# A change to a kernel

A Trainium2 kernel in Tile. Each change is traced through the code before it is run; then its result is given, and at the end why.

## The inputs

From the reference program:

~~~python
D_MODEL = 1024
BATCH = 1
SEQ = 512
DEPTH = 1
GDN_HEADS = 8
GDN_HEAD_DIM = 64
GDN_WIDTH = GDN_HEADS * GDN_HEAD_DIM
GDN_CONV = 4
GDN_CHUNK = 64
RWKV_HEADS = 8
RWKV_HEAD_DIM = 64
RWKV_WIDTH = RWKV_HEADS * RWKV_HEAD_DIM
DECAY_LORA = 64
ICLR_LORA = 64
GATE_LORA = 160
RWKV_COLS = 3 * RWKV_WIDTH + DECAY_LORA + ICLR_LORA + GATE_LORA
IN_SIZES = (3 * GDN_WIDTH, GDN_WIDTH, GDN_HEADS, GDN_HEADS, RWKV_COLS, D_MODEL, D_MODEL)
D_IN = 3 * GDN_WIDTH + GDN_WIDTH + 2 * GDN_HEADS + RWKV_COLS + 2 * D_MODEL
D_FF = 2816
FFN_CONV = 3
NORM_EPS = 1e-6
LNX_EPS = 64e-5
kernel_name = "hybrid_gdn_rwkv7_convglu_adaln"
_first_inputs = setup_inputs
_narrow_inputs = setup_inputs
~~~

The reference program's inputs, by name, type and shape:

~~~text
x: float32 [1, 512, 1024]
c: float32 [1, 1024]
w_ada: float32 [1, 1024, 6144]
b_ada: float32 [1, 6144]
norm1_w: float32 [1, 1024]
w_in: float32 [1, 1024, 5936]
conv_gdn: float32 [1, 4, 1536]
a_log: float32 [1, 8]
dt_bias: float32 [1, 8]
onorm_gdn: float32 [1, 64]
w_branch_gdn: float32 [1, 512, 1024]
mu_rwkv: float32 [1, 1824]
w0: float32 [1, 512]
w2: float32 [1, 64, 512]
a0: float32 [1, 512]
a2: float32 [1, 64, 512]
g2: float32 [1, 160, 512]
k_k: float32 [1, 512]
k_a: float32 [1, 512]
r_k: float32 [1, 8, 64]
lnx_w: float32 [1, 512]
lnx_b: float32 [1, 512]
w_branch_rwkv: float32 [1, 512, 1024]
w_out: float32 [1, 1024, 1024]
norm2_w: float32 [1, 1024]
w_ffn_in: float32 [1, 1024, 5632]
conv_ffn: float32 [1, 3, 2816]
w_ffn_out: float32 [1, 2816, 1024]
norm_f_w: float32 [1024]
~~~

## The kernel

This version passes the check below. Parts that the changes do not touch are left out, as marked.

~~~python
import math
from contextlib import ExitStack
import concourse.bass as bass
import concourse.tile as tile
from concourse import mybir
F32 = mybir.dt.float32
F32R = mybir.dt.float32r
AF = mybir.ActivationFunctionType
ALU = mybir.AluOpType
PSUM = bass.MemoryType.PSUM
DRAM = bass.MemoryType.DRAM
D = 1024
T = 512
KT = 8
DFF = 2816
NF = DFF // 128
C = 64
NC = T // C
EPS = 1e-6
LNX = 64e-5
H = T // 2
COLS = {}
# ... lines 23 to 28 left out
NCOLS = _n
CONS = {}
# ... lines 31 to 35 left out
NCONS = _n
T_LO3, T_GK, T_GQ, T_GV, T_LO1, T_LO2, T_RK, T_RR, T_RV, T_Z, T_GA, T_GB = (
    0, 1, 5, 9, 13, 14, 15, 19, 23, 27, 31, 39)
NT_IN = 47
def body(ctx, tc, io, out, tap=lambda name, ap: None):
    nc = tc.nc
    pe, act, dve, pool, sp = nc.tensor, nc.scalar, nc.vector, nc.gpsimd, nc.sync
    const = ctx.enter_context(tc.tile_pool(name="const", bufs=1))
    sl = ctx.enter_context(tc.tile_pool(name="sl", bufs=1))
    wp = ctx.enter_context(tc.tile_pool(name="wp", bufs=1))
    tp = ctx.enter_context(tc.tile_pool(name="tp", bufs=1))
    hp = ctx.enter_context(tc.tile_pool(name="hp", bufs=1))
    ps = ctx.enter_context(tc.tile_pool(name="ps", bufs=1, space=PSUM))
    dr = ctx.enter_context(tc.tile_pool(name="dr", bufs=1, space=DRAM))
    def slot(i, dtype=F32):
        return sl.tile([128, 2048], dtype, name=f"slot{i}", tag=f"slot{i}")
    def slot2(i, dtype=F32):
        return sl.tile([128, 4096], dtype, name=f"slotd{i}", tag=f"slotd{i}")
    def bank(tag, bufs):
        return ps.tile([128, 512], F32, name=f"ps_{tag}", tag=tag, bufs=bufs)
    mm = lambda: bank("mm", 2)
# ... lines 57 to 59 left out
    quarter = lambda t: [t[:, T * k:T * k + T] for k in range(4)]
    order = {"load": None, "ops": []}
    after = mybir.DependencyInfo(mybir.DependencyClass.NoSync, mybir.DependencyReason.DATA)
    def table(name, behind=()):
        i = act.preload_act_table_set(name)
        for o in order["ops"] + ([order["load"]] if order["load"] is not None else []) + list(behind):
            tc.add_manual_dep(i.ins, o.ins.name, after, reason="table order")
        order["load"], order["ops"] = i, []
    def fn(*a, **k):
        i = act.activation(*a, **k)
        tc.add_manual_dep(i.ins, order["load"].ins.name, after, reason="table order")
        order["ops"].append(i)
        return i
    SIG, EXP, SILU = "sigmoid_and_others", "natural_log_exp_and_others", "silu_and_others"
    def tmp(tag, bufs=2):
        return tp.tile([128, 512], F32, name=f"tmp_{tag}", tag=tag, bufs=bufs)
    xs = [slot(10), slot(11)]
    xT = lambda k: xs[k // 4][:, T * (k % 4):T * (k % 4) + T]
    cols = const.tile([128, NCOLS], F32, name="cols")
    cons = const.tile([128, NCONS], F32, name="cons")
    diag = slot2(1)[:, 0:D]
    sc_ = const.tile([128, KT], F32, name="sc")
    cc = const.tile([128, KT], F32, name="cc")
    one = const.tile([128, 128], F32, name="one")
# ... lines 84 to 87 left out
    def col(name, j=0, w=1):
        o = COLS[name][0] + j
        return cols[:, o:o + w]
    def con(name):
        o, w = CONS[name]
        return cons[:, o:o + w]
    ident, tri_gt, cumtri = (con(n) for n in ("ident", "tri_gt", "cumtri"))
    mask2 = con("mask2").rearrange("p (a t) -> p a t", a=2)
    tri_le, sel, ones_x = con("tri_le"), con("sel"), con("ones_x")
    kc = const.tile([128, 4], F32, name="kc")
    for j, v in enumerate((EPS, LNX)):
        pool.memset(kc[:, j:j + 1], v)
    pool.memset(one, 1.0)
    ones_r = const.tile([128, 128], F32R, name="ones_r")
    ones_bd = ones_r.bitcast(F32)
    for e in range(2):
        for f in range(2):
            pool.tensor_scalar(ones_r[64 * e:64 * e + 64, 64 * f:64 * f + 64],
                               one[64 * e:64 * e + 64, 64 * f:64 * f + 64], float(e == f), None, op0=ALU.mult)
    eps, lnx = kc[:, 0:1], kc[:, 1:2]
    def raw_tile():
        return wp.tile([128, 1024], F32, name="raw", tag="raw", bufs=2)
    def split(hi, lo, src, eng=dve, behind=()):
        i = act.copy(hi, src)
        for o in behind:
            tc.add_manual_dep(i.ins, o.ins.name, after, reason="place")
        j = eng.tensor_tensor(lo, src, hi.bitcast(F32), op=ALU.subtract)
        if behind:
            tc.add_manual_dep(j.ins, last["norm"].ins.name, after, reason="place")
    blocks = lambda a: [a[:, 128 * j:128 * j + 128] for j in range(a.shape[-1] // 128)]
    def weights(src, n, spare=None):
        raw = raw_tile()
        sp.dma_start(raw[:, :n], src)
        if spare is not None:
            parts = spare()
            for at, hi, lo in parts:
                split(hi, lo, raw[:, at:at + hi.shape[-1]])
            return [sum((blocks(q[i]) for q in parts), []) for i in (1, 2)]
        hi = wp.tile([128, 1024], F32R, name="whi", tag="whi", bufs=2)
        lo = wp.tile([128, 1024], F32R, name="wlo", tag="wlo", bufs=2)
        split(hi[:, :n], lo[:, :n], raw[:, :n])
        return blocks(hi), blocks(lo)
    def tmp_r(tag):
        return tp.tile([128, 512], F32R, name=f"tmp_{tag}", tag=tag, bufs=2)
    def block_sum(p, src, tag, eng=pool):
        hi, lo = tmp_r(tag), tmp_r("sp")
        split(hi, lo, src, eng)
        pe.matmul(p, ones_r, hi, start=True, stop=False)
        pe.matmul(p, ones_r, lo, start=False, stop=True)
    last = {"step": None, "hold": False, "gate": None, "norm": None}
    def step(*a, **k):
        last["step"] = pe.matmul(*a, **k)
    def mm3(p, w, j, x, start, stop):
        hi, lo = (a[j] for a in w)
        xh, xl = x
        i = pe.matmul(p, hi, xh, start=start, stop=False)
        if last["hold"]:
            tc.add_manual_dep(i.ins, last["step"].ins.name, after, reason="place")
        pe.matmul(p, hi, xl, start=False, stop=False)
        pe.matmul(p, lo, xh, start=False, stop=stop)
        return i
    mod = const.tile([128, 48], F32, name="mod")
    half = const.tile([128, 48], F32, name="half")
    A1 = const.tile([128, 8], F32, name="A1")
    A2 = const.tile([128, 8], F32, name="A2")
    def ada(j, w):
        sp.dma_start(w, io["w_ada"][j])
        i = dve.tensor_tensor_reduce(out=w, in0=w, in1=cond, scale=1.0, scalar=col("b_ada", j), op0=ALU.mult,
                                 op1=ALU.add, accum_out=mod[:, j:j + 1])
        if last["norm"] is not None:
            tc.add_manual_dep(i.ins, last["norm"].ins.name, after, reason="place")
    def ada_half(j, u):
        w = wp.tile([128, T], F32, name="wada", tag="wada")
        part = slice(T * u, T * u + T)
        sp.dma_start(w, io["w_ada"][j][:, part])
        i = dve.tensor_tensor_reduce(out=w, in0=w, in1=cond[:, part], scale=1.0,
                                 scalar=half[:, j:j + 1] if u else col("b_ada", j), op0=ALU.mult, op1=ALU.add,
                                 accum_out=(mod if u else half)[:, j:j + 1])
        if last["gate"] is not None:
            tc.add_manual_dep(i.ins, last["gate"].ins.name, after, reason="place")
            last["gate"] = None
    first_half = []
    ada_rest = [(j, u) for j in range(16, 48) for u in range(2)]
    queue, done = [], set()
    def product(label, src, xs_, evac, psum=mm, late=0, halves=False, spare=None):
        n = src.shape[-1] // 128
        pieces = [dict(src=src[:, 128 * k0:128 * min(k0 + 8, n)], k0=k0, n=min(8, n - k0), w=None, spare=spare if k0 == 16 else None)
                  for k0 in range(0, n, 8)]
        return dict(label=label, pieces=pieces, n=n, xs=xs_, evac=evac, psum=psum, late=late, halves=halves)
    def stream():
        while queue:
            it = queue.pop(0)
            for _ in range(min(it["late"], len(ada_rest))):
                ada_half(*ada_rest.pop(0))
            for i, q in enumerate(it["pieces"]):
                for a in (it["pieces"][i:] + [b for nx in queue[:2] for b in nx["pieces"]])[:2]:
                    if a["w"] is None:
                        a["w"] = weights(a["src"], a["n"] * 128, a["spare"])
                if it["halves"]:
                    continue
                if i == 0:
                    p = it["psum"]()
                for k in range(q["n"]):
                    at = q["k0"] + k
                    mm3(p, q["w"], k, it["xs"][at], at == 0, at == it["n"] - 1)
                    if at == it["n"] - 1:
                        it["evac"](p)
                        done.add(it["label"])
                    yield
            for u in range(2 if it["halves"] else 0):
                part = slice(H * u, H * u + H)
                p = it["psum"]()[:, 0:H]
                for q in it["pieces"]:
                    for k in range(q["n"]):
                        at = q["k0"] + k
                        mm3(p, q["w"], k, [x[:, part] for x in it["xs"][at]], at == 0, at == it["n"] - 1)
                        yield
                it["evac"](p, u, part)
                done.add(it["label"])
    def insert(items):
        at = 0
        while at < len(queue) and queue[at]["pieces"][0]["w"] is not None:
            at += 1
        queue[at:at] = items
    def prefetch():
        for it in queue[:2]:
            a = it["pieces"][0]
            a["w"] = weights(a["src"], a["n"] * 128)
    gen = [None]
    def fill(n=1):
        for _ in range(n):
            if gen[0] is None:
                if not queue:
                    return
                gen[0] = stream()
            try:
                next(gen[0])
            except StopIteration:
                gen[0] = None
    def need(*labels):
        while not all(l in done for l in labels):
            fill()
    def drain():
        while queue or gen[0] is not None:
            fill()
    def rstd_of(p, scale, dst, bias=eps):
        fn(dst, p, AF.Ln, bias=bias, scale=scale)
        return fn(dst, dst, AF.Exp, scale=-0.5)
    hh = [hp.tile([128, T], F32R, name=f"hh{k}", tag=f"hh{k}") for k in range(KT)]
    hl = [hp.tile([128, T], F32R, name=f"hl{k}", tag=f"hl{k}") for k in range(KT)]
    def norm_h(hi, lo, src, rstd, A, B):
        t = tmp("acc")[:, 0:src.shape[-1]]
        last["norm"] = dve.scalar_tensor_tensor(t, src, A, rstd, op0=ALU.mult, op1=ALU.mult)
        i = act.activation(hi, t, AF.Identity, bias=B)
        dve.scalar_tensor_tensor(lo, t, B, hi.bitcast(F32), op0=ALU.add, op1=ALU.subtract)
        return i
    def first_tiles(src, count, banks, xs_, ready, side, cut=False, behind=()):
        for k in range(KT):
            ready(k)
            raw = raw_tile()
            sp.dma_start(raw[:, :128 * count].rearrange("p (n j) -> p n j", n=count),
                         src[0:count].rearrange("n p j -> p n j")[:, :, k * 128:(k + 1) * 128])
            hi = wp.tile([128, 1024], F32R, name="whi", tag="whi", bufs=2)
            lo = wp.tile([128, 1024], F32R, name="wlo", tag="wlo", bufs=2)
            split(hi[:, :128 * count], lo[:, :128 * count], raw[:, :128 * count], side if k else dve, () if k else behind)
            if k == 0 and cut:
                begun = []
                for part in (slice(0, H), slice(H, T)):
                    for i in range(count):
                        m = mm3(banks[i][:, part], (blocks(hi), blocks(lo)), i, [x[:, part] for x in xs_[0]],
                                part.start == 0, False)
                        begun.append(m)
                        if i + count < len(begun):
                            tc.add_manual_dep(m.ins, begun[i].ins.name, after, reason="first in the bank")
                continue
            for i in range(count):
                mm3(banks[i], (blocks(hi), blocks(lo)), i, xs_[k], k == 0, k == KT - 1)
    cond = const.tile([128, D], F32, name="cond")
    table(EXP)
    fn(sc_, cc, AF.Exp, scale=-1.0)
    dve.tensor_scalar(sc_, sc_, 1.0, None, op0=ALU.add)
    dve.reciprocal(sc_, sc_)
    dve.tensor_tensor(sc_, sc_, cc, op=ALU.mult)
    pool.affine_select(out=diag.rearrange("p (k t) -> p k t", k=KT), in_=sc_.unsqueeze(2).broadcast_to([128, KT, 128]),
                       pattern=[[0, KT], [-1, 128]], base=0, channel_multiplier=1, compare_op=ALU.is_equal, fill=0.0)
    for u in range(2):
        p = pc()
        pe.matmul(p, one, diag[:, T * u:T * u + T], start=True, stop=True)
        act.copy(cond[:, T * u:T * u + T], p)
    total = tmp("rs")
    for k in range(KT):
        sq = total if k == 0 else tmp("sq")
        act.activation(sq, xT(k), AF.Square)
        if k > 0:
            dve.tensor_tensor(total, total, sq, op=ALU.add)
    p = pa()
    pe.matmul(p, one, total, start=True, stop=True)
    rstd = tmp("rs")
    whole = [rstd_of(p, 1.0 / D, rstd)]
    first_ps = [mm(), mm(), pa(), pa(), pc(), pc(), pc()]
    hx = list(zip(hh, hl))
    made = []
    def first_h(k):
        w = slot((2, 3, 8, 9, 12)[k]) if k < 5 else slot2((0, 2, 1)[k - 5])
        ada(8 + k, w[:, 0:D])
        ada(k, w[:, D:2 * D])
        dve.scalar_tensor_tensor(A1[:, k:k + 1], mod[:, 8 + k:9 + k], 1.0, col("norm1", k),
                                 op0=ALU.add, op1=ALU.mult)
        made.append(norm_h(hh[k], hl[k], xT(k), rstd, A1[:, k:k + 1], mod[:, k:k + 1]))
    first_tiles(io["w_in"], 7, first_ps, hx, first_h, pool, behind=whole)
    sp.dma_start(cons, io["cons"])
    def inproj(t, evac, psum=mm):
        queue.append(product(t, io["w_in"][t], hx, evac, psum, late=2 if t >= T_GB else 2 if t >= T_GA else 0 if t >= T_Z else 0))
    omu = const.tile([128, 15], F32, name="omu")
    pool.tensor_scalar(omu, cols[:, COLS["mu"][0]:COLS["mu"][0] + 15], -1.0, 1.0, op0=ALU.mult, op1=ALU.add)
    oka = const.tile([128, 4], F32, name="oka")
    pool.tensor_scalar(oka, col("k_a", 0, 4), -1.0, 1.0, op0=ALU.mult, op1=ALU.add)
    def conv(acc, p, w, taps):
        act.activation(acc, p, AF.Copy, scale=w[:, taps - 1:taps])
        for i in range(1, taps):
            dve.scalar_tensor_tensor(acc[:, i:], p[:, :T - i], w[:, taps - 1 - i:taps - i], acc[:, i:],
                                     op0=ALU.mult, op1=ALU.add)
    def token_shift(dst, p, mu, one_mu, n=128):
        act.activation(dst[:n], p[:n], AF.Copy, scale=one_mu[:n])
        dve.scalar_tensor_tensor(dst[:n, 1:], p[:n, :T - 1], mu[:n], dst[:n, 1:], op0=ALU.mult, op1=ALU.add)
    def spill(dst):
        def f(p):
            o = tmp("sp")
            act.copy(o, p)
            sp.dma_start(dst, o)
        return f
    kqs = slot2(0)
    kq = kqs.rearrange("p (a c t) -> p a c t", a=2, c=4)
    gv = ct4(slot(2))
    lora = ct4(slot(11))
    lo1, w2, a2, wt = lora[:, 0], lora[0:65, 1], lora[:, 2], lora[0:65, 3]
    sg2 = const.tile([128, T], F32, name="sg2")
    sg3 = const.tile([32, T], F32, name="sg3")
    sp.dma_start(w2, io["w2"])
    sp.dma_start(a2[64:128], io["a2"])
    pool.memset(wt[64:65], 1.0)
    def gkq(a, j, side=False):
        def f(p):
            acc, w = tmp("sg" if side else "acc"), col("conv_gdn", 4 * (4 * (1 - a) + j), 4)
            if side:
                act.activation(acc, p, AF.Copy, scale=w[:, 3:4])
                for i in range(1, 4):
                    t = tmp("sp")
                    act.activation(t[:, :T - i], p[:, :T - i], AF.Copy, scale=w[:, 3 - i:4 - i])
                    pool.tensor_tensor(acc[:, i:], acc[:, i:], t[:, :T - i], op=ALU.add)
            else:
                conv(acc, p, w, 4)
            fn(kq[:, a, j], acc, AF.Silu)
        return f
    inproj(T_GQ + 2, gkq(1, 2, True), pa)
    inproj(T_GQ + 3, gkq(1, 3))
    inproj(T_LO1, lambda p: token_shift(lo1, p, col("mu_lo", 0), omu[:, 12:13]))
    inproj(T_LO2, lambda p: token_shift(sg2, p, col("mu_lo", 1), omu[:, 13:14]))
    for j in range(4):
        inproj(T_GV + j, lambda p, j=j: conv(gv[:, j], p, col("conv_gdn", 4 * (8 + j), 4), 4))
    prefetch()
    table(SILU, made)
    p = first_ps[0]
    ba = tmp("rs")
    act.copy(ba[32:64], p[32:64])
    token_shift(sg3, p, col("mu_lo", 2), omu[:, 14:15], 32)
    for j in range(4):
        gkq(0, j)(first_ps[1 + j])
        if j < 2:
            gkq(1, j)(first_ps[5 + j])
    need(T_GQ + 3)
    p = pa()
    bav = p[:, 0:64].rearrange("p (c x) -> p c x", c=NC)
# ... lines 361 to 364 left out
    beta = const.tile([128, NC, 4], F32, name="beta")
    gl = const.tile([128, NC, 4], F32, name="gl")
    table(EXP)
    fn(beta, bav[:, :, 0:4], AF.Exp, scale=-1.0)
    dve.tensor_scalar(beta, beta, 1.0, None, op0=ALU.add)
    dve.reciprocal(beta, beta)
    sx = const.tile([128, NC, 4], F32, name="sx")
    s1 = const.tile([128, NC, 4], F32, name="s1")
    s2 = const.tile([128, NC, 4], F32, name="s2")
    s3 = const.tile([128, NC, 4], F32, name="s3")
    nea = const.tile([128, 4], F32, name="nea")
    bc = lambda a: a.unsqueeze(1).broadcast_to([128, NC, 4])
    dve.tensor_tensor(sx, bav[:, :, 4:8], bc(col("dt_bias", 0, 4)), op=ALU.add)
    act.activation(s1, sx, AF.Abs)
    fn(s1, s1, AF.Exp, scale=-1.0)
    dve.tensor_scalar(s2, s1, 1.0, None, op0=ALU.add)
    fn(s3, s2, AF.Ln)
    dve.tensor_scalar(s2, s2, -1.0, None, op0=ALU.add)
    dve.tensor_scalar(gl, s2, 0.0, None, op0=ALU.is_equal)
# ... lines 384 to 390 left out
    last["gate"] = dve.scalar_tensor_tensor(gl, s3, -1.0, bc(nea), op0=ALU.mult, op1=ALU.mult)
    def l2norm(dst, scale):
        sq = tmp("sq")
        pool.tensor_tensor(sq, dst, dst, op=ALU.mult)
        q = pa()
        pe.matmul(q, ones_bd, sq, start=True, stop=True)
        rs = tmp("rs")
        rstd_of(q, 1.0, rs)
        dve.scalar_tensor_tensor(dst, dst, scale, rs, op0=ALU.mult, op1=ALU.mult)
# ... lines 400 to 407 left out
    kdec = const.tile([128, NC, 4], F32, name="kdec")
# ... lines 409 to 430 left out
    def hs(e):
        return slice(64 * e, 64 * e + 64)
    def heads():
        for ct in range(4):
            for e in range(2):
                yield ct, e, hs(e)
    q4 = lambda a: a.rearrange("p (h k) -> p h k", h=4)
    def quads():
        for e in range(2):
            for b in range(2):
                i0 = (e * 2 + b) * 32
                r0 = 64 * e + 32 * b
                yield e, b, i0, slice(r0, r0 + 32)
    def solve(sv, name, work):
        lsc = dr.tile([128, 32, 32], F32, name=f"lsc_{name}")
        tsc = dr.tile([128, 32, 32], F32, name=f"tsc_{name}")
        usc = dr.tile([128, 32, 32], F32, name=f"usc_{name}")
# ... lines 448 to 455 left out
        pr = tp.tile([128, 1024], F32, name="pr", tag="pr")
# ... lines 457 to 475 left out
        for h in range(2):
            i_ = slice(16 * h, 16 * h + 16)
            p = pa().rearrange("p (i t) -> p i t", i=16)
            ht = tmp("sg").rearrange("p (i t) -> p i t", i=16)
            for i in range(16):
                for e in range(2):
# ... lines 482 to 485 left out
            for e in range(2):
                hi_r = slice(64 * e + 32, 64 * e + 64)
                act.copy(ht[hi_r], p[hi_r])
            p = pa().rearrange("p (i t) -> p i t", i=16)
            for i in range(16):
# ... lines 491 to 495 left out
            for e in range(2):
                lo_r = slice(64 * e, 64 * e + 32)
                act.mul(sv[lo_r, i_, 32:64], p[lo_r], -1.0)
    def to_natural(src, place, quiet=False):
        for b in range(4):
            p = pa().rearrange("p (h e k) -> p h e k", h=4, e=2)
            for ct in range(4):
                pe.transpose(p[:, ct].rearrange("p e k -> p (e k)"), src[:, ct, 128 * b:128 * b + 128], ident)
            for c in range(2):
                for e in range(2):
                    (act.copy if e == c or quiet else dve.tensor_copy)(place(e, 2 * b + c), p[hs(c), :, e, :])
            fill(1)
    cht = lambda a: a.rearrange("p (c h t) -> p c h t", c=NC, h=4)
    gs = slot2(2)
    ginv = cht(gs[:, 0:2048])
    ke, qe = kq[:, 0], kq[:, 1]
    qs = [qe, ct4(gs[:, 2048:4096])]
    for c in range(NC):
# ... lines 514 to 517 left out
        dve.tensor_tensor(ginv[:, c], p[:, :, 0], ee[:, c], op=ALU.mult)
        pool.tensor_tensor(qs[1][hs(1), :, tc_], qe[hs(1), :, tc_], eg[hs(1), :, tc_], op=ALU.mult)
        for e in range(2):
            q = hs(1 - e)
            dve.tensor_tensor(qs[e][q, :, tc_], p[q, :, 1], ee[q, c], op=ALU.mult)
    egl = const.tile([128, 4, NC], F32, name="egl")
    gsolve = solve(gs[:, 0:2048].rearrange("p (i t) -> p i t", i=32), "g", 10)
    next(gsolve)
    pool.tensor_copy(egl, eg.rearrange("p h (c t) -> p h c t", c=NC)[:, :, :, C - 1])
    gkn = slot(9).rearrange("p (c h k) -> p c h k", c=NC, h=4)
    to_natural(kq[:, 0], lambda e, c: gkn[hs(1 - e), c])
    for ct in range(4):
        dve.tensor_tensor(qe[hs(0), ct], qe[hs(0), ct], eg[hs(0), ct], op=ALU.mult)
        pool.tensor_tensor(kq[:, 0, ct], kq[:, 0, ct], eg[:, ct], op=ALU.mult)
    need(T_GV + 3)
    table(SILU)
    need(T_LO2)
    fn(wt[0:64], lo1[0:64], AF.Tanh)
    for j in range(4):
        fn(gv[:, j], gv[:, j], AF.Silu)
    gvn = slot(8).rearrange("p (c h k) -> p c h k", c=NC, h=4)
    to_natural(gv, lambda e, c: gvn[hs(1 - e), c])
    rv_, rk_ = ct4(slot(2)), ct4(slot(3))
    ar = slot2(1).rearrange("p (a c t) -> p a c t", a=2, c=4)
    rr_ = ar[:, 1]
    zsc = dr.tile([4, 128, T], F32, name="zsc")
    ysc = dr.tile([KT, 128, T], F32, name="ysc")
    asc = dr.tile([KT, 128, T], F32, name="asc")
    bsc = dr.tile([KT, 128, T], F32, name="bsc")
    xsc = dr.tile([KT, 128, T], F32, name="xsc")
    def shift_in(t, dst, m):
        inproj(t, lambda p: token_shift(dst, p, col("mu", m), omu[:, m:m + 1]))
    for j in range(4):
        shift_in(T_RK + j, rk_[:, j], 4 + j)
        shift_in(T_RR + j, rr_[:, j], j)
    for j in range(4):
        shift_in(T_RV + j, rv_[:, j], 8 + j)
    for j in range(4):
        inproj(T_Z + j, spill(zsc[j]))
    for n in range(KT):
        inproj(T_GA + n, spill(asc[n]))
    for n in range(KT):
        inproj(T_GB + n, spill(bsc[n]))
    lw = ct4(slot(12))
    fill(2)
    table(SIG)
    fn(sg2, sg2, AF.Sigmoid)
    fn(sg3, sg3, AF.Sigmoid)
    for b in range(4):
        p = pa()
        pe.matmul(p, wt[:, 128 * b:128 * b + 128], w2, start=True, stop=True)
        fn(lw[:, b], p, AF.Sigmoid)
        fill(1)
    for _ in gsolve:
        pass
    need(T_RR + 3)
    aa = ct4(slot(10))
    bonus = ct4(slot(11))
    pend = const.tile([128, 4, NC], F32, name="pend")
    ch = lambda a: a.rearrange("p (c t) -> p c t", c=NC)
    def prepare():
        for ct in range(4):
            p = pa()
            pe.matmul(p, a2[64:128, 128 * ct:128 * ct + 128], lo1[64:128], start=True, stop=True)
            fn(aa[:, ct], p, AF.Sigmoid, bias=col("a0", ct))
            yield
        table(EXP)
        for ct in range(4):
            sq = tmp("sq")
            act.activation(sq, rk_[:, ct], AF.Square, scale=col("k_k", ct))
            p = pa()
            for b in range(4):
                pe.matmul(p[:, 128 * b:128 * b + 128], lw[:, b, 128 * ct:128 * ct + 128], cumtri,
                          start=True, stop=True)
            pinc, pi = tmp("acc"), tmp("sg")
            fn(pinc, p, AF.Exp)
            fn(pi, p, AF.Exp, scale=-1.0)
            yield
            p = pa()
            pe.matmul(p, ones_bd, sq, start=True, stop=True)
            kk = tmp("rs")
            rstd_of(p, 1.0, kk)
            dve.scalar_tensor_tensor(kk, rk_[:, ct], col("k_k", ct), kk, op0=ALU.mult, op1=ALU.mult)
            pool.tensor_copy(ch(ar[:, 0, ct])[:, :, 0:1], ch(kk)[:, :, 0:1])
            pool.tensor_copy(pend[:, ct], ch(pinc)[:, :, C - 1])
            dve.tensor_tensor(ch(ar[:, 0, ct])[:, :, 1:], ch(kk)[:, :, 1:], ch(pinc)[:, :, 0:C - 1], op=ALU.mult)
            pool.tensor_tensor(kk, aa[:, ct], kk, op=ALU.mult)
            yield
            t = tmp("sq")
            dve.tensor_scalar(t, aa[:, ct], col("k_a", ct), oka[:, ct:ct + 1], op0=ALU.mult, op1=ALU.add)
            dve.tensor_tensor(rk_[:, ct], rk_[:, ct], t, op=ALU.mult)
            dve.tensor_tensor(aa[:, ct], kk, pi, op=ALU.mult)
            dve.scalar_tensor_tensor(t, rk_[:, ct], col("r_k", ct), rr_[:, ct], op0=ALU.mult, op1=ALU.mult)
            pool.tensor_tensor(rk_[:, ct], pi, rk_[:, ct], op=ALU.mult)
            dve.tensor_tensor(rr_[:, ct], rr_[:, ct], pinc, op=ALU.mult)
            p = pa()
            pe.matmul(p, ones_bd, t, start=True, stop=True)
            act.copy(bonus[:, ct], p)
            yield
    prep = prepare()
    def quarter_tile(tag, bufs=2):
        return q4(tp.tile([128, 256], F32, name=tag, tag=tag, bufs=bufs))
    def more(n):
        next(prep, None)
        fill(n)
    S = None
    last["hold"] = True
    for c in range(NC):
        tc_ = slice(c * C, (c + 1) * C)
        if c == 0:
            z = gvn[:, 0]
            sv = [quarter_tile("cv") for _ in range(2)]
        else:
            p = q4(pc()[:, 0:256])
            for ct, e, r in heads():
# ... lines 633 to 643 left out
        for e in range(2):
            act.copy(sv[e][hs(1 - e)], p[hs(1 - e)])
        more(1)
        if c < NC - 1:
# ... lines 648 to 652 left out
            if c == 0:
                act.copy(S2, p)
            else:
                pool.tensor_tensor(S2, S, egl[:, :, c].unsqueeze(2).broadcast_to([128, 4, C]), op=ALU.mult)
                dve.tensor_tensor(S2, S2, p, op=ALU.add)
        p = q4(pc()[:, 0:256])
        for ct, e, r in heads():
            q = slice(0, 128) if c > 0 else hs(1 - e)
            step(p[r, ct], sv[e][q, ct], qs[e][q, ct, tc_], start=True, stop=True)
        act.copy(qe[:, :, tc_], p)
        if c < NC - 1:
            sv = [quarter_tile("cv") for _ in range(2)]
            for e in range(2):
                act.copy(sv[e][hs(e)], S2[hs(e)])
        S = S2
        more(3)
    last["hold"] = False
    go = qe
    tap("go", go)
# ... lines 672 to 677 left out
    def scores2(left, flip, first, second, n):
        for c in range(NC):
            p = pa().rearrange("p (h a t) -> p h a t", h=4, a=2)
            for ct, e, r in heads():
                pe.matmul(p[hs(1 - e) if flip else r, ct], left[r, ct, c * C:(c + 1) * C],
                          ar[r, :, ct, c * C:(c + 1) * C], start=True, stop=True)
            for a, dst in ((0, first), (1, second)):
                for q in (hs(1), hs(0)) if isinstance(dst, list) else (slice(0, 128),):
                    d = dst[(q.start == 0) == flip][q, c] if isinstance(dst, list) else dst[:, c]
                    act.copy(d, p[q, :, a])
                    if isinstance(dst, list):
                        pool.tensor_tensor(d, d, mask2[q, a].unsqueeze(1).broadcast_to([64, 4, C]), op=ALU.mult)
            fill(n)
    rs_ = slot2(2)
    inv = cht(rs_[:, 0:2048])
    ss = [cht(rs_[:, 2048:4096]), cht(kqs[:, 0:2048])]
    sa_ = [ar[:, 0], ct4(kqs[:, 2048:4096])]
    scores2(bh, False, inv, ss, 0)
    rsolve = solve(rs_[:, 0:2048].rearrange("p (i t) -> p i t", i=32), "r", 12)
    next(rsolve)
    gah, gal = slot(9, F32R), slot(8, F32R)
    ga_h, ga_l = quarter(gah), quarter(gal)
    for ct in range(4):
        sq = tmp("sq")
        act.activation(sq, go[:, ct], AF.Square)
        p = pa()
        pe.matmul(p, ones_bd, sq, start=True, stop=True)
        rs = tmp("rs")
        rstd_of(p, 1.0 / C, rs)
        dve.scalar_tensor_tensor(go[:, ct], go[:, ct], col("onorm"), rs, op0=ALU.mult, op1=ALU.mult)
        fill(1)
    need(T_Z + 3)
    table(SILU)
    for ct in range(4):
        zt, sg = tmp("sg"), tmp("acc")
        sp.dma_start(zt, zsc[ct])
        fn(zt, zt, AF.Silu)
        dve.tensor_tensor(sg, go[:, ct], zt, op=ALU.mult)
        split(ga_h[ct], ga_l[ct], sg)
    gx = list(zip(ga_h, ga_l))
    insert([product(("bg", n), io["w_bg"][n], gx, spill(ysc[n])) for n in range(KT)])
    sp.dma_start(sa_[1][hs(1)], sa_[0][hs(1)])
    scores2(kh, True, [x.rearrange("p h (c t) -> p c h t", c=NC) for x in sa_], ss, 0)
    need(("bg", KT - 1))
    vs = [cht(slot(8)), cht(slot(9))]
    need(T_RV + 3)
    for ct in range(4):
        pool.tensor_tensor(bonus[:, ct], bonus[:, ct], rv_[:, ct], op=ALU.mult)
    to_natural(rv_, lambda e, c: vs[e][hs(1 - e), c], True)
    kb = [ct4(slot(2)), bh]
    to_natural(bh, lambda e, c: kb[e][hs(e), :, c * C:(c + 1) * C], True)
    to_natural(kh, lambda e, c: kb[e][hs(1 - e), :, c * C:(c + 1) * C], True)
    for _ in rsolve:
        pass
    M = None
    last["hold"] = True
    for c in range(NC):
        tc_ = slice(c * C, (c + 1) * C)
        p = q4(pc()[:, 0:256])
        for ct, e, r in heads():
            q = slice(0, 128) if c > 0 else hs(1 - e)
            step(p[r, ct], sa_[e][q, ct, tc_], vs[e][q, c, ct], start=True, stop=True)
        z = quarter_tile("cz")
        act.copy(z, p)
        fill(3)
        p = q4(pc()[:, 0:256])
# ... lines 744 to 748 left out
        if c < NC - 1:
# ... lines 750 to 755 left out
            if c > 0:
                t = quarter_tile("cv")
                dve.tensor_tensor(t, M, p, op=ALU.add)
            for e in range(2):
                dve.tensor_tensor(vs[e][hs(e), c + 1], t[hs(e)], pl[hs(e)], op=ALU.mult)
            (dve if c == 0 else pool).tensor_tensor(M2, t, pl, op=ALU.mult)
        p = q4(pc()[:, 0:256])
        for ct, e, r in heads():
            step(p[r, ct], vs[e][:, c, ct], ss[e][:, c, ct], start=ct == 0, stop=c == 0 and ct == 3,
                 skip_group_check=True)
        if c > 0:
            for ct, e, r in heads():
                step(p[r, ct], M[r, ct], ar[r, 1, ct, tc_], start=False, stop=ct == 3, skip_group_check=True)
        act.copy(ar[:, 1, :, tc_], p)
        M = M2
        fill(2)
    last["hold"] = False
    ry = ar[:, 1]
    tap("ry", ry)
    g2s = slot2(2)
    g2a, g2b = g2s[:, 0:T], g2s[0:32, T:2 * T]
    sp.dma_start(g2a, io["g2"][0:128])
    sp.dma_start(g2b, io["g2"][128:160])
    table(EXP)
    rb_h, rb_l = quarter(slot(2, F32R)), quarter(slot(12, F32R))
    for ct in range(4):
        y = ry[:, ct]
        p = pa()
        block_sum(p, y, "sg")
        t = tmp("acc")
        dve.scalar_tensor_tensor(t, p, -1.0 / C, y, op0=ALU.mult, op1=ALU.add)
        fill(1)
        sq = tmp("sq")
        act.activation(sq, t, AF.Square)
        p = pa()
        block_sum(p, sq, "sg")
        rs = tmp("rs")
        rstd_of(p, 1.0 / C, rs, lnx)
        fill(1)
        dve.scalar_tensor_tensor(t, t, col("lnx_w", ct), rs, op0=ALU.mult, op1=ALU.mult)
        dve.scalar_tensor_tensor(t, t, col("lnx_b", ct), bonus[:, ct], op0=ALU.add, op1=ALU.add)
        p = pa()
        pe.matmul(p, g2a[:, 128 * ct:128 * ct + 128], sg2, start=True, stop=False)
        pe.matmul(p, g2b[:, 128 * ct:128 * ct + 128], sg3, start=False, stop=True)
        dve.tensor_tensor(t, t, p, op=ALU.mult)
        split(rb_h[ct], rb_l[ct], t)
        fill(2)
    drain()
    table(SIG)
    mh = [hp.tile([128, T], F32R, name=f"hh{k}", tag=f"hh{k}") for k in range(KT)]
    ml = [hp.tile([128, T], F32R, name=f"hl{k}", tag=f"hl{k}") for k in range(KT)]
    def merge(n):
        def f(p):
            t, sa_t, sb_t, ya_t = tmp("acc"), tmp("sg"), tmp("sq"), tmp("rs")
            sp.dma_start(sa_t, asc[n])
            sp.dma_start(sb_t, bsc[n])
            sp.dma_start(ya_t, ysc[n])
            fn(sa_t, sa_t, AF.Sigmoid)
            fn(sb_t, sb_t, AF.Sigmoid)
            pool.tensor_tensor(ya_t, sa_t, ya_t, op=ALU.mult)
            dve.tensor_tensor(t, sb_t, p, op=ALU.mult)
            dve.tensor_tensor(t, t, ya_t, op=ALU.add)
            split(mh[n], ml[n], t)
        return f
    bx = list(zip(rb_h, rb_l))
    for n in range(KT):
        queue.append(product(("br", n), io["w_br"][n], bx, merge(n), late=2))
    x2s = [slot(9), slot(3)]
    x2 = lambda k: x2s[k // 4][:, T * (k % 4):T * (k % 4) + T]
    for n in range(KT):
        sp.dma_start(x2(n), io["xT"][n])
    sums = [None]
    def residual(n, x, gate, then, total):
        def f(p, u=0, part=slice(0, T)):
            w = part.stop - part.start
            xp = x(n)[:, part]
            dve.scalar_tensor_tensor(xp, p, mod[:, gate + n:gate + n + 1], xp, op0=ALU.mult, op1=ALU.add)
            sq = tmp("sq")[:, 0:w]
            act.activation(sq, xp, AF.Square)
            if n == 0:
                sums[0] = tmp("rs")
                pool.tensor_copy(sums[0], sq)
            elif n < KT - 1:
                pool.tensor_tensor(sums[0], sums[0], sq, op=ALU.add)
            else:
                p = pa()[:, 0:w]
                pe.matmul(p, one, sums[0][:, part], start=True, stop=False)
                pe.matmul(p, one, sq, start=False, stop=True)
                total(p, u, part)
            then(n, xp, u, part)
        return f
    mx = list(zip(mh, ml))
    def keep(n, x, u, part):
        sp.dma_start(xsc[n][:, part], x)
    def total2(p, u, part):
        rstd_of(p, 1.0 / D, rstd2[:, part])
    for n in range(KT):
        queue.append(product(("o", n), io["w_out"][n], mx, residual(n, x2, 16, keep, total2), late=2, halves=n == KT - 1))
    need(("o", KT - 2))
    table(EXP)
    while ada_rest:
        ada_half(*ada_rest.pop(0))
    dve.scalar_tensor_tensor(A2, mod[:, 32:40], 1.0, col("norm2", 0, 8), op0=ALU.add, op1=ALU.mult)
    rstd2 = tmp("rs")
    drain()
    h2h = [hp.tile([128, T], F32R, name=f"hh{k}", tag=f"hh{k}") for k in range(KT)]
    h2l = [hp.tile([128, T], F32R, name=f"hl{k}", tag=f"hl{k}") for k in range(KT)]
    h2 = list(zip(h2h, h2l))
    ffn_ps = [mm(), mm(), pc(), pc(), pc(), pa(), pa()]
    made = []
    def second_h(k):
        if k == 2:
            table(SILU, made)
        for part in (slice(0, H), slice(H, T)) if k < 2 else (slice(0, T),):
            made.append(norm_h(h2h[k][:, part], h2l[k][:, part], x2(k)[:, part], rstd2[:, part], A2[:, k:k + 1],
                               mod[:, 24 + k:25 + k]))
    first_tiles(io["w_fi"], 7, ffn_ps, h2, second_h, dve, True)
    fh, fl, pieces = [], [], []
    ff = iter([(slot2, 0, F32R)] + [(slot, i, F32R) for i in (8, 10, 2, 12, 11)] + [(slot2, 2, F32R), (slot2, 1, F32R)])
    def piece():
        if not pieces:
            f, *a = next(ff)
            t = f(*a)
            pieces.extend(t[:, T * i:T * i + T] for i in range(8 if f is slot2 else 4))
        return pieces.pop(0)
    accs = {}
    def glu_gate(j):
        def f(p):
            accs[j] = acc = tmp("acc")
            conv(acc, p, col("conv_ffn", 3 * j, 3), 3)
            fn(acc, acc, AF.Silu)
        return f
    def glu_up(j):
        def f(p):
            t = tmp("sg")
            dve.tensor_tensor(t, accs[j], p, op=ALU.mult)
            fh.append(piece())
            fl.append(piece())
            split(fh[j], fl[j], t)
        return f
    for i in range(7, 2 * NF):
        queue.append(product(("fi", i), io["w_fi"][i], h2, (glu_up if i % 2 else glu_gate)(i // 2)))
    prefetch()
    for i in range(7):
        (glu_up if i % 2 else glu_gate)(i // 2)(ffn_ps[i])
    need(("fi", 2 * NF - 1))
    hx3 = [hp.tile([128, T], F32, name=f"x3_{k}", tag=f"hh{k}") for k in range(KT)]
    x3 = lambda k: hx3[k]
# ... lines 904 to 910 left out
    def scaled(n, x, u, part):
        act.activation(xn[n][:, part], x, AF.Copy, scale=col("normf", n))
        if n == KT - 1:
            for m in range(KT):
                eng = pool if m in (3, 5, 7) else dve
                eng.tensor_tensor(xn[m][:, part], xn[m][:, part], rstd3[:, part], op=ALU.mult)
                if m % 2:
                    v = ct4(xns[m // 4])[:, m % 4 - 1:m % 4 + 1, part]
                    sp.dma_start(out[m - 1:m + 1].rearrange("n p t -> p n t")[:, :, part], v)
    def total3(p, u, part):
        rstd_of(p, 1.0 / D, rstd3[:, part])
    def spare():
        hi, lo = ([hp.tile([128, T], F32R, name=f"sp{k}", tag=f"hl{k}") for k in ks] for ks in ((0, 1), (2, 3)))
        return [(0, hi[0], lo[0]), (T, hi[1][:, 0:H], lo[1][:, 0:H])]
# ... lines 925 to 928 left out
def _arrays(inputs):
# ... lines 930 to 935 left out
    w_in = f["w_in"][0]
# ... lines 937 to 961 left out
    same = (i[:, None] // 64) == (i[None, :] // 64)
# ... lines 963 to 968 left out
    le = np.tile((s64[:, None] <= s64[None, :]).astype(np.float32), (2, 1))
    lt = np.tile((s64[:, None] < s64[None, :]).astype(np.float32), (2, 1))
# ... lines 971 to 981 left out
        "w_in": tiled(perm), "w_bg": tiled(f["w_branch_gdn"][0]), "w_br": tiled(f["w_branch_rwkv"][0]),
        "w_out": tiled(f["w_out"][0]), "w_fi": tiled(w_fi), "w_fo": w_fo,
        "w2": np.concatenate([f["w2"][0], f["w0"][0][None]], axis=0), "a2": f["a2"][0], "g2": f["g2"][0]}
def build(shapes, tap_fn=None):
    import concourse.bacc as bacc
    nc = bacc.Bacc("TRN2", target_bir_lowering=False, num_devices=1)
    io = {n: nc.dram_tensor(f"in_{n}", s, F32, kind="ExternalInput").ap() for n, s in shapes.items()}
    out = nc.dram_tensor("out_yT", (8, 128, T), F32, kind="ExternalOutput").ap()
    with tile.TileContext(nc) as tc, ExitStack() as ctx:
        if tap_fn is None:
            body(ctx, tc, io, out)
        else:
            body(ctx, tc, io, out, lambda name, ap: tap_fn(nc, name, ap))
    return nc
def kernel(**inputs):
    import numpy as np
    from concourse.bass_utils import run_bass_kernel_spmd
    arrays = {n: np.ascontiguousarray(a) for n, a in _arrays(inputs).items()}
    nc = build({n: a.shape for n, a in arrays.items()})
    r = run_bass_kernel_spmd(nc, [{f"in_{n}": a for n, a in arrays.items()}], core_ids=[0])
    y = r.results[0]["out_yT"]
    return np.ascontiguousarray(y.reshape(D, T).T)[None]
~~~

## The check

Each version is built for the chip and then run in the instruction-level simulator with its race detector on. The run must end, and the outputs must be finite and agree with the reference within bounds. A version can fail by a data race, a semaphore race, a deadlock, NaN or inf, wrong values, a read of memory that it has not written, or a refusal by the build. The simulator fills memory that was never written with NaN and refuses most reads of bytes that still belong to an earlier tile. Tile gives a tile its slot at its first write; tiles of one tag take their slots in the order in which the code first writes them, while other ready work may be reordered; a deadlock over slots is found when the kernel is built.

## Change 1, to the kernel above

~~~diff
--- before.py
+++ after.py
@@ -169,14 +169,18 @@
     first_half = []
     ada_rest = [(j, u) for j in range(16, 48) for u in range(2)]
     queue, done = [], set()
-    def product(label, src, xs_, evac, psum=mm, late=0, halves=False, spare=None):
+    def product(label, src, xs_, evac, psum=mm, late=0, halves=False, spare=None, begin=None):
         n = src.shape[-1] // 128
         pieces = [dict(src=src[:, 128 * k0:128 * min(k0 + 8, n)], k0=k0, n=min(8, n - k0), w=None, spare=spare if k0 == 16 else None)
                   for k0 in range(0, n, 8)]
-        return dict(label=label, pieces=pieces, n=n, xs=xs_, evac=evac, psum=psum, late=late, halves=halves)
+        return dict(label=label, pieces=pieces, n=n, xs=xs_, evac=evac, psum=psum, late=late, halves=halves, begin=begin)
     def stream():
         while queue:
             it = queue.pop(0)
+            for nx in [it] + queue[:1]:
+                if nx["begin"] is not None:
+                    nx["begin"]()
+                    nx["begin"] = None
             for _ in range(min(it["late"], len(ada_rest))):
                 ada_half(*ada_rest.pop(0))
             for i, q in enumerate(it["pieces"]):
@@ -296,8 +300,8 @@
         made.append(norm_h(hh[k], hl[k], xT(k), rstd, A1[:, k:k + 1], mod[:, k:k + 1]))
     first_tiles(io["w_in"], 7, first_ps, hx, first_h, pool, behind=whole)
     sp.dma_start(cons, io["cons"])
-    def inproj(t, evac, psum=mm):
-        queue.append(product(t, io["w_in"][t], hx, evac, psum, late=2 if t >= T_GB else 2 if t >= T_GA else 0 if t >= T_Z else 0))
+    def inproj(t, evac, psum=mm, begin=None):
+        queue.append(product(t, io["w_in"][t], hx, evac, psum, late=4 if t >= T_GB else 3 if t >= T_GA else 0, begin=begin))
     omu = const.tile([128, 15], F32, name="omu")
     pool.tensor_scalar(omu, cols[:, COLS["mu"][0]:COLS["mu"][0] + 15], -1.0, 1.0, op0=ALU.mult, op1=ALU.add)
     oka = const.tile([128, 4], F32, name="oka")
@@ -554,10 +558,31 @@
         shift_in(T_RV + j, rv_[:, j], 8 + j)
     for j in range(4):
         inproj(T_Z + j, spill(zsc[j]))
+    sig_in = [False]
+    raw_gate = set()
+    fetched = {}
+    def fetch(label, tag, src):
+        def f():
+            fetched[label] = tmp(tag)
+            sp.dma_start(fetched[label], src)
+        return f
+    def gate(n, dst, with_y=None):
+        def f(p):
+            o = tmp("sp")
+            if sig_in[0]:
+                fn(o, p, AF.Sigmoid)
+            else:
+                act.copy(o, p)
+                raw_gate.add(n)
+            if with_y is not None:
+                y = fetched.pop(("y", with_y))
+                dve.tensor_tensor(o, o, y, op=ALU.mult)
+            sp.dma_start(dst, o)
+        return f
     for n in range(KT):
-        inproj(T_GA + n, spill(asc[n]))
-    for n in range(KT):
-        inproj(T_GB + n, spill(bsc[n]))
+        inproj(T_GA + n, gate(("a", n), asc[n], n), begin=fetch(("y", n), "rs", ysc[n]))
+    for n in range(KT - 2):
+        inproj(T_GB + n, gate(("b", n), bsc[n]))
     lw = ct4(slot(12))
     fill(2)
     table(SIG)
@@ -714,6 +739,8 @@
         fn(zt, zt, AF.Silu)
         dve.tensor_tensor(sg, go[:, ct], zt, op=ALU.mult)
         split(ga_h[ct], ga_l[ct], sg)
+    table(SIG)
+    sig_in[0] = True
     gx = list(zip(ga_h, ga_l))
     insert([product(("bg", n), io["w_bg"][n], gx, spill(ysc[n])) for n in range(KT)])
     sp.dma_start(sa_[1][hs(1)], sa_[0][hs(1)])
@@ -777,6 +804,7 @@
     sp.dma_start(g2a, io["g2"][0:128])
     sp.dma_start(g2b, io["g2"][128:160])
     table(EXP)
+    sig_in[0] = False
     rb_h, rb_l = quarter(slot(2, F32R)), quarter(slot(12, F32R))
     for ct in range(4):
         y = ry[:, ct]
@@ -800,26 +828,43 @@
         dve.tensor_tensor(t, t, p, op=ALU.mult)
         split(rb_h[ct], rb_l[ct], t)
         fill(2)
-    drain()
+    need(T_GB + KT - 3)
+    assert not any(k == "a" for k, n in raw_gate)
     table(SIG)
-    mh = [hp.tile([128, T], F32R, name=f"hh{k}", tag=f"hh{k}") for k in range(KT)]
-    ml = [hp.tile([128, T], F32R, name=f"hl{k}", tag=f"hl{k}") for k in range(KT)]
+    mh = quarter(slot(8, F32R)) + quarter(slot(10, F32R))
+    mls = slot2(0, F32R)
+    ml = [mls[:, T * k:T * k + T] for k in range(KT)]
+    gates = {}
+    def last_gate(n):
+        def f(p):
+            gates[n] = tmp("sq")
+            fn(gates[n], p, AF.Sigmoid)
+        return f
     def merge(n):
         def f(p):
-            t, sa_t, sb_t, ya_t = tmp("acc"), tmp("sg"), tmp("sq"), tmp("rs")
-            sp.dma_start(sa_t, asc[n])
-            sp.dma_start(sb_t, bsc[n])
-            sp.dma_start(ya_t, ysc[n])
-            fn(sa_t, sa_t, AF.Sigmoid)
-            fn(sb_t, sb_t, AF.Sigmoid)
-            pool.tensor_tensor(ya_t, sa_t, ya_t, op=ALU.mult)
+            t = tmp("acc")
+            if n in gates:
+                sb_t = gates[n]
+            else:
+                sb_t = fetched[("b", n)]
+                if ("b", n) in raw_gate:
+                    fn(sb_t, sb_t, AF.Sigmoid)
             dve.tensor_tensor(t, sb_t, p, op=ALU.mult)
-            dve.tensor_tensor(t, t, ya_t, op=ALU.add)
+            dve.tensor_tensor(t, t, fetched[("a", n)], op=ALU.add)
             split(mh[n], ml[n], t)
+        return f
+    def merge_in(n):
+        def f():
+            fetch(("a", n), "sg", asc[n])()
+            if n < KT - 2:
+                fetch(("b", n), "sq", bsc[n])()
         return f
     bx = list(zip(rb_h, rb_l))
     for n in range(KT):
-        queue.append(product(("br", n), io["w_br"][n], bx, merge(n), late=2))
+        queue.append(product(("br", n), io["w_br"][n], bx, merge(n), begin=merge_in(n)))
+        if n in (1, 3):
+            g = KT - 2 + n // 2
+            queue.append(product(T_GB + g, io["w_in"][T_GB + g], hx, last_gate(g)))
     x2s = [slot(9), slot(3)]
     x2 = lambda k: x2s[k // 4][:, T * (k % 4):T * (k % 4) + T]
     for n in range(KT):
~~~

### Trace

1. The hunks in order.
- `product` gains `begin`. `stream` runs the `begin` of `it` and of `queue[:1]` when it pops `it`.
- `inproj` passes `begin` and changes `late` to 3 or 4.
- GA products get `gate(("a", n), asc[n], n)` with `begin=fetch(("y", n), "rs", ysc[n])`. GB 0 to 5 get `gate`. Tags are "rs" and "sp", DRAM tiles `asc`, `bsc`, `ysc`.
- `table(SIG)` and `sig_in[0] = True` come before the bg insert, `sig_in[0] = False` after the later `table(EXP)`.
- `drain()` becomes `need(T_GB + KT - 3)` plus an assert.
- `mh` moves to slots 8 and 10, `ml` to slotd0.
- `merge` reads `fetched` tiles (tags "sg", "sq") or `gates` (tag "sq"). GB6 and GB7 are queued after br1 and br3.

2. `late`: each product takes `min(it["late"], len(ada_rest))` of 64 halves. GA takes 8*3 = 24 and GB0 to 5 take 6*4 = 24, leaving 16. The out products take 2 each, 14 by n = 6, and `while ada_rest` takes the remainder. All `mod` columns are still made: columns 16 to 23 are the first 16 halves, consumed within GA. Nothing is lost here.

3. Is `ysc[n]` written before `fetch` reads it? The queue order is ..., Z2, Z3, GA0, GA1, ... . When Z3 is popped, `queue[:1]` is GA0, so `sp.dma_start(fetched[label], src)` with `ysc[0]` is emitted. Z3 is popped no later than `need(T_Z + 3)`, and the bg products are inserted only after that. The only writer of `ysc[0]` is bg0's `spill`. So this read comes before every write of `ysc[0]`.

4. Could `insert` put bg in front of GA0? While Z3 streams, the lookahead `[:2]` loads weights for Z3 and GA0, and `insert` skips items whose `w` is set. bg0 to bg7 therefore go behind GA0, and GA0's evacuation multiplies by `y` from unwritten DRAM. GA1 is begun when bg7 is popped, after the bg1 evacuation, so its read is proper, as are those of GA2 to GA7. One real fault stands: a read of unwritten DRAM for n = 0.

5. Does the assert on `raw_gate` fire? Each `w_in` product has 8 yields. After RR3 (64), printed fills are 8*4 in the first chunk loop and 4 in the go loop, giving 100 of the 128 needed for Z3, so on the printed lines GA0 is evacuated after `table(SIG)`. After bg7 there are 12 + 40 = 52 printed fills against 56 for GA1 to GA7. The missing 4 would come from `rsolve`, whose lines are partly left out. This stays open and carries no weight.

6. Tag "rs" (2 slots): a held `y` tile with an intervening EXP-phase `rs` could block. In the go loop Z3 is not yet popped on the printed counts (100 < 120). Between bg7 and the later `table(EXP)` no other "rs" tile is printed. If GA7 is done by then, all `y` tiles are released. Nothing definite follows.

7. New homes of `mh` and `ml`. Slot 8 and slotd0 held `vs[0]`, `ss[1]` and `sa_[1]`, all last used in the M loop. Slot 10 held `aa`, which is reached through `bh`/`kh` names on lines partly left out; its printed readers precede the M loop's end or sit in that loop. `x2s` uses slots 9 and 3, `rb` uses 2 and 12, so no overlap shows. The `hh`/`hl` tiles must stay live for GB6 and GB7, and they do, because `h2h` is the next user. Shapes match: 4 + 4 quarters and 8 slices of 512 in 4096.

8. Now tag "sq" with `bufs=2` in the merge phase. The queue is br0, br1, GB6, br2, br3, GB7, br4, br5, br6, br7. Code order of first writes:
- pop br0: b0, then b1 for br1;
- pop br1: the follower GB6 has no `begin`;
- pop GB6: the follower br2 gives b2; its evacuation writes `gates[6]`;
- pop br2: follower br3 gives b3;
- pop br3: follower GB7, nothing;
- pop GB7: follower br4 gives b4; its evacuation writes `gates[7]`;
- pop br4: follower br5 gives b5.
The sequence is b0, b1, b2, g6, b3, b4, g7, b5.

9. Slot allocation by hand. b0 and b1 take both slots; merge 0 and merge 1 free them. b2 and g6 take them. Merge 2 frees b2's slot for b3, merge 3 frees it for b4. g7 needs a slot while g6 and b4 hold both; merge 4 can run without g7, since GB7's output sits in one "mm" bank and br4 uses the other. Merge 4 frees b4 and g7 takes that slot. Now g6 and g7 hold both slots. g6 is last read by `dve.tensor_tensor(t, sb_t, p, op=ALU.mult)` in merge 6, g7 in merge 7.

10. Is b5 really needed before merge 6? `if n < KT - 2` holds for n = 5 (5 < 6), so b5 is fetched in "sq", and merge 5 reads `fetched[("b", 5)]`. b5 waits for g6's release, thus for merge 6. Could merge 6 run ahead of merge 5 by reordering? Each merge begins with `t = tmp("acc")`, whose first write is that multiply. Tiles of one tag are first written in code order, so merge 6's "acc" tile cannot be first written before merge 5's. Merge 5's waits for b5. The cycle is b5 -> merge 6 -> merge 5 -> b5, independent of timing.

11. Tag "sg": a0, a1, ... are each read by their own merge. a(n+1) needs only merge n-1, so that tag runs freely up to merge 5 and offers no escape for the "sq" cycle.

12. Ranking. Two faults are certain on the printed lines. The "sq" cycle involves slot allocation and is found when the kernel is built, before the simulator could meet the unwritten `ysc[0]`. The latter would come first only if the builder itself objected to that read. The forecast is a slot deadlock at build, with the unwritten read as the next candidate.

Verdict before the run: it deadlocks (chance of passing: 3 in 100).

### Result

The version deadlocked.

~~~text
DeadlockException: Deadlock detected!
Tile tmp_sq_4670 (needed by I-4671, InstDMACopy from kernel.py::567) is waiting for a slot of tag 'sq' of pool 'tp' (bufs=2); all of that tag's slots are held by tmp_sq_4576, tmp_sq_4666.
Tile tmp_sg_4724 (needed by I-4725, InstDMACopy from kernel.py::567) is waiting for a slot of tag 'sg' of pool 'tp' (bufs=2); all of that tag's slots are held by tmp_sg_4668, tmp_sg_4697.
Tile ps_mm_4756 (needed by I-4757, InstMatmult from kernel.py::143) is waiting for a slot of tag 'mm' of pool 'ps' (bufs=2); all of that tag's slots are held by ps_mm_4705, ps_mm_4732.
Tile whi_4782 (needed by I-4784, InstTensorCopy from kernel.py::111) is waiting for a slot of tag 'whi' (without tag= or offset=, a tile's tag is its name) of pool 'wp' (bufs=2); all of that tag's slots are held by whi_4728, whi_4752.
Tile raw_4865 (needed by I-4866, InstDMACopy from kernel.py::120) is waiting for a slot of tag 'raw' (without tag= or offset=, a tile's tag is its name) of pool 'wp' (bufs=2); all of that tag's slots are held by raw_4780, raw_4823.
If the tiles on a line above must be live at the same time, raise bufs= for their tag or give some of them another tag.
  line 1045, in kernel: nc = build({n: a.shape for n, a in arrays.items()})
  line 1035, in build: with tile.TileContext(nc) as tc, ExitStack() as ctx:
~~~

## Trying a fix

Steps 8 to 10 found it: tmp_sq_4670 is b5, and its slots' holders tmp_sq_4576 and tmp_sq_4666 are g6 and g7. The gates need another tag; "rs" is idle there. Steps 3 and 4 found the unwritten ysc[0]: a product without y must precede GA0.

~~~diff
--- before.py
+++ after.py
@@ -580,7 +580,8 @@
             sp.dma_start(dst, o)
         return f
+    inproj(T_GB, gate(("b", 0), bsc[0]))
     for n in range(KT):
         inproj(T_GA + n, gate(("a", n), asc[n], n), begin=fetch(("y", n), "rs", ysc[n]))
-    for n in range(KT - 2):
+    for n in range(1, KT - 2):
         inproj(T_GB + n, gate(("b", n), bsc[n]))
     lw = ct4(slot(12))
@@ -804,4 +805,5 @@
     sp.dma_start(g2a, io["g2"][0:128])
     sp.dma_start(g2b, io["g2"][128:160])
+    need(T_GA + KT - 1)
     table(EXP)
     sig_in[0] = False
@@ -838,5 +840,5 @@
     def last_gate(n):
         def f(p):
-            gates[n] = tmp("sq")
+            gates[n] = tmp("rs")
             fn(gates[n], p, AF.Sigmoid)
         return f
~~~

Gates 6 and 7 take the two "rs" slots, and `sums` follows their merges, so b5 has a free "sq" slot. GB0 now stands where GA0 was prefetched, so all of bg goes before GA0 and y0 is read after bg0's spill. GA7 needs eight more fills, and the added `need` makes sure that it is done before `table(EXP)`. Left-out fills that run past Z3, or left-out "rs" tiles, remain the risk. Chance of passing: 79 in 100.

The patched version passed the check.

The run confirms that gates in "rs" clear the slot cycle; the patched version was not run on a chip. The patch cures the fault. Moving GB0 and adding `need(T_GA + KT - 1)` were not tested alone. GB0 takes the one place in front of bg that GA0 had in change 1, and `need` fixes a point by which GA7 is done. A product that "must precede GA0" is too strong: merge 0 could multiply by `ysc[0]` instead.

## Why change 1 failed

The deciding rule: tiles of one tag are first written in code order, as the stated check says, and when all slots are held a waiting tile gets one only when a holder's last use has run. Before the change, each merge fetched its own "sq" tile and read it itself, so no "sq" tile outlived its merge.

The second fault has another rule. A read of a DRAM tile that stands in the code before the tile's first write has no write to wait for, and it finds memory that was never written. Before the change, `merge` read `ysc[n]` after `drain()`, when every bg spill had been emitted. The change moved that read to the `begin` of a GA product, and GA0's is run when Z3 is popped.

On a chip. The build stops while the instructions are being ordered, so no program exists and nothing reaches a chip.

The trace in hindsight. Steps 8 to 10 decided it: the first-write order, both slots held by g6 and g7, and the `acc` order that stops merge 6 overtaking merge 5. Step 11 fits too, as "sg" stalls only at a7.

Steps 5 and 7 rested partly on left-out lines (`solve`, the `bh`/`kh` names) and stayed open. The first result settles step 5: the assert runs while `body` is traced, and the deadlock was raised later, on leaving the `TileContext`, so the assert did not fire. The patched version keeps `mh` and `ml` in slots 8, 10 and slotd0 and passed, so step 7's new homes hold under the check.

The second fault, `ysc[0]` read before bg0's spill writes it, follows from steps 3 and 4, but no run showed it: the build stopped first, and the patched version mended both at once.

To carry over. When a queued product gains a prefetch or a long-lived result in a rotating tag, list that tag's first writes in emission order and check that each waiting tile's slot is freed by a reader that does not itself come behind that tile's own reader, whether through another tag's order or through any other wait. Check too that each prefetch is emitted after the write that it reads.
